# A change to a kernel

A Trainium2 kernel in raw Bass. Each change is traced through the code before it is run; then its result is given, and at the end why.

## The inputs

From the reference program:

~~~python
D_MODEL = 2048
BATCH = 1
SEQ = 256
DEPTH = 1
N_MEM = 256
D_MIX = 2 * D_MODEL
D_SSD = D_MIX // 2
D_SC = D_MIX - D_SSD
SSD_HEADDIM = 64
SSD_HEADS = D_SSD // SSD_HEADDIM
SSD_GROUPS = 4
SSD_STATE = 128
SSD_CONV = 4
SSD_CHUNK = 256
D_XBC = D_SSD + 2 * SSD_GROUPS * SSD_STATE
DT_MIN = 1e-3
DT_MAX = 1e-1
SC_CONV = 3
SC_GROUPS = 16
XA_HEADS = 4
XA_HEADDIM = 128
D_XA = XA_HEADS * XA_HEADDIM
D_FF = ((8 * D_MODEL + 3 * 256 - 1) // (3 * 256)) * 256
NORM_EPS = 1e-5
D_IN_PROJ = D_SSD + D_XBC + SSD_HEADS + 3 * D_SC
IN_SPLITS = [D_SSD,
             D_SSD + D_XBC,
             D_SSD + D_XBC + SSD_HEADS,
             D_SSD + D_XBC + SSD_HEADS + D_SC,
             D_SSD + D_XBC + SSD_HEADS + 2 * D_SC]
D_MIX_2 = D_MODEL
D_POOL = D_MIX_2 // 4
D_HYENA = 3 * D_MIX_2 // 8
D_GMLP = D_MIX_2 - D_POOL - D_HYENA
POOL_WINDOWS = (2, 4, 8, 16)
N_POOL_GROUPS = len(POOL_WINDOWS)
POOL_GROUP_DIM = D_POOL // N_POOL_GROUPS
HYENA_GROUP_DIM = 128
CHUNK = 128
def setup_inputs(seed=0):
    out = dict(first_inputs(seed))
    for name, value in second_inputs(seed + 1).items():
        if name != "x":
            out[name + "_2"] = value
    return out
def setup_inputs(seed=0):
    import zlib
    import numpy as np
    out = dict(_drawn_inputs(seed))
    spreads = {}
    factors = {'ssd_conv_b': 3.171,
     'd_skip': 6.956,
     'ssd_norm': 4.543,
     'sc_norm': 4.616,
     'mem_norm': 8.0,
     'norm_xa': 8.0,
     'norm_ffn': 4.46,
     'pool_b_2': 6.734,
     'hy_short_b_2': 8.0,
     'hy_filt_freq1_2': 8.0,
     'hy_filt_freq2_2': 23.059,
     'gm_ln_g_2': 3.082,
     'gm_ln_b_2': 8.0,
     'ffn_conv_b_2': 5.179,
     'norm_ffn_2': 3.046}
    for name, (base, spread) in spreads.items():
        noise = np.random.default_rng([zlib.crc32(name.encode()), seed]).standard_normal(out[name].shape)
        drawn = base * np.exp(spread * noise) if base else spread * noise
        out[name] = __import__('jax').numpy.asarray(drawn.astype(out[name].dtype))
    for name, factor in factors.items():
        out[name] = (out[name] * factor).astype(out[name].dtype)
    return out
~~~

## The kernel

This version passes the check below. Parts that the changes do not touch are left out, as marked.

~~~python
import concourse.bass as bass
from concourse import mybir
F32 = mybir.dt.float32
F32R = mybir.dt.float32r
ALU = mybir.AluOpType
ACT = mybir.ActivationFunctionType
AX = mybir.AxisListType
D = 2048
FT = 44
UN = 1024
NRAW = 4
NW = 4
AHEAD = 3
SC = 128.0 ** -0.5
PARAMS = [
    ("norm_mix", 16), ("conv_w", 96), ("conv_b", 24), ("ssd_norm", 16), ("d_skip", 16),
    ("sc_w", 48), ("sc_norm", 16), ("mem_norm", 16), ("norm_xa", 16), ("norm_ffn", 16),
    ("norm_final", 16), ("norm_mix_2", 16), ("pool_b", 4), ("pool_scale", 4), ("hy_w", 54),
    ("hy_b", 18), ("hy_skip", 6), ("norm_ffn_2", 16), ("fc_w", 264), ("fc_b", 88),
    ("dt_bias", 1), ("a_log", 1), ("f_b1", 1), ("f_fr1", 1), ("f_b2", 1),
    ("f_fr2", 1), ("rcnt", 64),
]
POFF = {}
# ... lines 24 to 27 left out
NPAR = _o
MAP = {}
# ... lines 30 to 35 left out
NWORDS = _o
class Col:
    def __init__(self, n, kind, i, src, c, groups, X, w, kn, ph, pair):
        self.n, self.kind, self.i, self.src, self.c = n, kind, i, src, c
        self.groups, self.X, self.w, self.kn, self.ph = groups, X, w, kn, ph
        self.pair = n % 2 if pair is None else pair
        self.before = None
class Waits:
    def __init__(self, e):
        self.e, self.passed = e, {}
    def wait_ge(self, sem, n):
        if self.passed.get(id(sem), 0) < n:
            self.e.wait_ge(sem, n)
            self.passed[id(sem)] = n
EVAC = ("k", "u", "c", "b", "bc", "xs", "z", "q", "gate", "up", "hv", "hx1", "hx0", "pool", "gu")
CONV = {"c": 3, "bc": 4, "xs": 4, "hv": 3, "hx1": 3, "hx0": 3, "gate2": 3, "up2": 3}
def columns():
    cols, units = [], []
    def add(kind, i, src, c, groups, X, ph, w=256, kn=4, pair=None, run=True):
        col = Col(len(cols), kind, i, src, c, list(groups), X, w, kn, ph, pair)
        col.before = ([None] + [d for d in cols if d.pair == col.pair])[-1]
        cols.append(col)
        if run:
            units.extend((col, g) for g in col.groups)
        return col
# ... lines 61 to 119 left out
    def turned(kind, chunk, wd, ph):
        for c in range(4):
            add(kind, c, wd, c, [k // 2 for k in chunk[::2]], "F1", ph, w=512, kn=2, pair=c if c > 1 else None)
    ffn(0, 2, "w_gate", "w_up", "w_down", 3)
    for kind, base, n in (("hv", 8, 3), ("hx1", 5, 3), ("gv", 14, 0), ("hx0", 2, 3), ("pool", 0, 2), ("gu", 11, 3)):
# ... lines 125 to 136 left out
        col.first, col.last = mine[0], mine[-1]
    return cols, units
COLS, UNITS = columns()
NU = len(UNITS)
def of(kind):
    return [c for c in COLS if c.kind == kind]
def convs(col):
    return CONV.get(col.kind + "2" if col.kind in ("gate", "up") and col.ph == 4 else col.kind, 0)
# ... lines 145 to 172 left out
EVN, CVN, RTN, RDN, PREV = tables()
U_OSC = [[c for c in COLS if c.src == "w_osc"][7].last, [c for c in COLS if c.src == "w_osc"][-1].last]
U_OSSD = [c for c in COLS if c.src == "w_ossd"][-1].last
U_X1 = [max(c.last for c in COLS if c.X == "1" and c.ph == ph) for ph in range(5)]
U_O = [c for c in COLS if c.src == "w_o"][-1].last
U_V = of("v")[0].last
U_O0 = [c for c in COLS if c.src == "w_o"][0].first
U_DOWN = [[c for c in COLS if c.src == w] for w in ("w_down", "w_down_2")]
U_OUT2 = [c for c in COLS if c.src == "w_out_2"][-1].last
SSD0 = {}
def slot_reader(f, kt):
    if kt < 16:
        return U_O if f == 0 else U_OUT2
    return [c for c in U_DOWN[f] if c.groups[0] * c.kn <= kt - 16 < (c.groups[-1] + 1) * c.kn][-1].last
def schedule():
    at = {}
    def put(s, piece, i):
        at.setdefault(s, []).append((piece, i))
# ... lines 191 to 205 left out
    def root(step, ni, d=(0, 1, 1, 2)):
        put(step, "nfin", ni)
        put(step + d[0], "nroot", ni)
        put(step + d[1], "nfinb", ni)
        put(step + d[2], "nbc", ni)
        put(step + d[3], "ntr", ni)
        put(step + d[3] + 1, "nrs", ni)
    root(10, 0)
    for st in range(2):
# ... lines 215 to 223 left out
    for c in COLS:
# ... lines 225 to 373 left out
        if c.kind == "hv" and c.i == 0:
            put(c.first, "bload", 0)
        if c.kind == "hx1":
            put(e + 3, "zmul", c)
# ... lines 378 to 402 left out
        if c.kind == "pool":
            if c.i == 0:
                for n in range(3):
                    put(c.first + (13, 17, 25)[n], "hout", n)
                    put(c.first + (14, 18, 26)[n], "houth", n)
            for i in range(2):
                put(e + 2 + i, "pool0", 2 * c.i + i)
                put(e + 5 + i, "pool1", 2 * c.i + i)
                put(e + 6 + i, "pool2", 2 * c.i + i)
        if c.kind == "gu":
            put(e + 2, "ugelu", c)
            put(e + 3, "umul", c)
            put(e + 4, "umulh", c)
    for step in at:
        at[step].sort(key=lambda p: (p[0] not in ("ev", "res", "resn", "ores", "vcopy", "vgelu", "nrs", "nrs2") and p != ("nadd", 0)) + (p[0] == "ssd3"))
    return at
ONE = [(k, 0, m) for k in range(8) for m in range(2)]
EVEN = [(k, i, m) for k in range(4) for i in range(2) for m in range(2)]
HEAD = ([(k, i, m) for m in range(2) for k in range(2) for i in range(2)] + [(2, i, m) for m in range(2) for i in range(2)] +
        EVEN[12:])
TWOS = [(k, i, m) for k in range(4) for m in range(2) for i in range(2)]
OTHER = {"nmm", "nmm2", "ntr", "ntr2", "snt", "bmm", "dt5", "cbm", "ssd0", "ssd3", "sn0", "fz1m", "fz2m", "fhm", "fkm", "ztm", "zfm", "zim",
         "gmm", "pool1", "att0", "att3", "htr"}
def unit_orders():
    broken = {s + 1: {piece for piece, i in PLAN[s]} & OTHER for s in STEPS if s >= 0}
    starts = sorted({0, *(s for s, other in broken.items() if other and s < NU),
                     *(u for u in range(1, NU) if UNITS[u - 1][0].src in ("w_v", "w_o", "w_down_2", "w_gv1") and
                       UNITS[u][0].src != UNITS[u - 1][0].src)})
    order = []
    for a, b in zip(starts, starts[1:] + [NU]):
        if broken.get(a, set()) - {"bmm", "fhm"}:
            order += [TWOS if q == 0 else HEAD if q % 4 == 1 else EVEN for q in range(b - a)]
        else:
            order += [HEAD if q % 4 == 0 else EVEN for q in range(b - a)]
    order[0] = EVEN
    return order
PLAN = schedule()
STEPS = sorted(PLAN)
ORDER = unit_orders()
XCH = ((0, 1), (1, 2), (2, 4), (4, 8), (8, 12), (12, 16))
def halves(u):
    return 4 * u + 4 if u < 2 else u + 7
def program(nc, T_):
    guards = []
    def sem(name):
        g = nc.semaphore(name)
        guards.append(g)
        return g.__enter__()
    BASE = (nc.sbuf_base + 31) // 32 * 32
    slab = nc.sbuf_tensor("slab", [128, NWORDS + 8], F32)
    slab.__enter__()
    def at(name, words, dt=F32, base=None):
        return nc.alloc_sbuf_tensor_at(name, [128, words], dt, offset=4 * MAP[base or name] + BASE)
    hT = at("hT", 4096)
    X1 = at("X1", 8192, F32R)
    XG = at("XG", 8192, F32R)
    Gf = at("Gf", 8192, F32, base="XG")
    raw = at("raw", NRAW * UN)
    wh = at("wh", NW * UN, F32R)
    wl = at("wl", NW * UN, F32R)
    par = at("par", NPAR)
    ident = at("ident", 128)
    ones = at("ones", 128)
    gg = at("gg", 16)
    Tt = at("T", 13 * 256)
    Rt = at("R", 6 * 264)
    RS = at("RS", 512)
    A = at("A", 13824)
    XM = at("XM", 13824, F32R, base="A")
    pguards = [nc.psum_tensor(f"ps{i}", [128, 512], F32) for i in range(8)]
    banks = [g.__enter__() for g in pguards]
    d_raw = [sem(f"d_raw{i}") for i in range(NRAW)]
    d_x = [sem(f"d_x{i}") for i in range(len(XCH))]
    d_part = [sem(f"d_part{i}") for i in range(4)]
    d_par0, d_par, d_ident, d_mask, d_f1, d_f2, d_b2 = (sem("d_" + n) for n in ("par0", "par", "ident", "mask", "f1", "f2", "b2"))
    d_out = [sem(f"d_out{i}") for i in range(3)]
    hi, lo, mm, mm0, mmv = sem("hi"), sem("lo"), sem("mm"), sem("mm0"), sem("mmv")
    evA, evD, evS, cvA, cvV = (sem(n) for n in ("evA", "evD", "evS", "cvA", "cvV"))
    rA, rD, rP = sem("rA"), sem("rD"), sem("rP")
    mh, ml, x1h, x1l = sem("mh"), sem("ml"), sem("x1h"), sem("x1l")
    bsh, bsl, yh, yl, oh, ol, ph, pl, poh, pol, hoh, hol, guh, gul = (sem(n) for n in (
        "bsh", "bsl", "yh", "yl", "oh", "ol", "ph", "pl", "poh", "pol", "hoh", "hol", "guh", "gul"))
    sq, acc, fold, nmm, nsq, nv = (sem(n) for n in ("sq", "acc", "fold", "nmm", "nsq", "nv"))
    sq2, acc2, fold2, nmm2, fA, fv, hA, hP = (sem(n) for n in ("sq2", "acc2", "fold2", "nmm2", "fA", "fv", "hA", "hP"))
    s_ones, s_pad, s_gg, vc = (sem(n) for n in ("ones", "pad", "gg", "vc"))
    d_tok, tsq, nbc, ntr, nrs = [sem(f"d_tok{i}") for i in range(2)], sem("tsq"), sem("nbc"), sem("ntr"), sem("nrs")
    snb, snt, snc = (sem(n) for n in ("snb", "snt", "snc"))
    cG, bG, bsq, bsqV, gn, brA, br = (sem(n) for n in ("cG", "bG", "bsq", "bsqV", "gn", "brA", "br"))
    dtA, dtV, dtP, xbc, cb, cbv, zs = (sem(n) for n in ("dtA", "dtV", "dtP", "xbc", "cb", "cbv", "zs"))
    d_acs, d_bb = sem("d_acs"), [sem(f"d_bb{i}") for i in range(3)]
    sT, sx, sR, sE, sMg, sMv, sY, s4, s5, sS, s6 = (sem(n) for n in (
        "sT", "sx", "sR", "sE", "sMg", "sMv", "sY", "s4", "s5", "sS", "s6"))
    snm, snA, snv, yv = (sem(n) for n in ("snm", "snA", "snv", "yv"))
    qk, sm, dv, ex, pt, ptc, pv = (sem(n) for n in ("qk", "sm", "dv", "ex", "pt", "ptc", "pv"))
    gs, pr = sem("gs"), sem("pr")
    fP, fV, fl, fsA, fsV = sem("fP"), sem("fV"), sem("fl"), sem("fsA"), sem("fsV")
# ... lines 499 to 503 left out
    def P(name, i=0, p=128):
        return par[0:p, POFF[name] + i:POFF[name] + i + 1]
    def a_(off, n, p=128):
        return A[0:p, off:off + n]
    def tile(i, n=1):
        return Tt[:, 256 * i:256 * (i + n)]
    def EVb(c, i=0, n=1):
        return tile(2 * (c.n % 2) + i, n)
    def Sb(c, i=0, n=1):
        return tile(4 + 2 * (c.n % 2) + i, n)
    def Rb(c, i):
        k = 2 * (c.n % 2) + i
        return Rt[:, 264 * k:264 * k + 264]
    def hp(q, st):
        return hT[:, 1024 * q + 512 * st:1024 * q + 512 * st + 512]
    def ocol(a, st, n=1):
        return vT[:, 160 + a + st:160 + a + st + n]
    gfin = lambda q: a_(4096 + 512 * q, 512)
    def bank(c, i):
        return banks[2 * c.pair + i]
    def dx(k):
        return d_x[[k < b for a, b in XCH].index(True)]
    def hk(k, n=1):
        return hT[:, k * 256:(k + n) * 256]
    def Xhi(X, k):
        return X[:, k * 512:k * 512 + 256]
    def Xlo(X, k):
        return X[:, k * 512 + 256:k * 512 + 512]
    def rsb(ni):
        i = (ni + 1) % 2
        return RS[:, 256 * i:256 * i + 256]
    memT = a_(8192, 4096)
    tok = lambda st: a_(4096 + 2048 * st, 2048)
    MORD = (0, 1, 2, 3, 12, 13, 14, 15, 4, 5, 6, 7, 8, 9, 10, 11)
    kT = lambda i: a_(12288 + 256 * i, 256)
    vv = lambda mt: Gf[:, 2048 + 512 * mt:2560 + 512 * mt]
    VC = of("v")[0]
# ... lines 541 to 544 left out
    XS = lambda j: a_(2048 + 256 * (j % 8), 256)
    ZS = lambda j: a_(4096 + 256 * (j % 8), 256)
    BT = lambda g: a_(6144 + 256 * g, 256)
    CT = lambda g: a_(7168 + 256 * g, 256)
# ... lines 549 to 557 left out
    acs_dram = nc.dram_tensor("acs_rows", (16, 512), F32).ap()
    sacc = lambda g: tile(8 + g % 2)
    srs = lambda g: Rt[:, 264 * (4 + g % 2) + 3:264 * (4 + g % 2) + 259]
    vT = tile(12)
    qT = lambda hd: Gf[:, 3072 + 256 * hd:3328 + 256 * hd]
    Pp = lambda hd: Gf[:, 4096 + 512 * hd:4608 + 512 * hd]
    PT = lambda hd: Gf[:, 6144 + 512 * hd:6656 + 512 * hd]
    st_ = lambda hd, st, i: a_(13312 + 16 * hd + 8 * st + i, 1)
    KS = a_(0, 3072).rearrange("p (m c) -> p m c", m=4)
# ... lines 567 to 584 left out
    def norm_of(c):
        return 1 if c.kind == "k" else c.ph + 1 if c.ph else 0
    def ev_done(c):
        if c.kind == "r":
            return rP, RTN[c.n]
        if c.kind == "rn":
            return (acc2, c.i) if c.i < 7 else (nmm2, 1)
        return evD, EVN[c.n]
    def s_done(c):
        n = 2 * c.i + 2
        if c.kind == "rn":
            return (acc, 7 * c.ph + c.i) if c.i < 7 else (nmm, c.ph + 1)
        return {"c": (cG, n), "b": (bG, n), "bc": (xbc, n), "xs": (xbc, n + 8), "gate": (pr, n), "up": (pl, n),
                "hx1": (zm, n), "pool": (pV, 7 * n), "gu": (gul, n)}[c.kind]
    def xtile(c, k):
        if c.X == "M":
            return XM, k, ml, MORD.index(k) + 1
        if c.X == "1":
            return X1, k, x1l, 16 * c.ph + k + 1
        if c.X == "S":
            return XG, k, bsl, k + 1
        if c.X == "Y":
            return XG, k, yl, k + 1
        if c.X == "O":
            return XG, k, ol, k + 1
        if c.X == "Z":
            return (XG, k, *((pol, k + 1) if k < 4 else (hol, k - 3) if k < 10 else (gul, k - 9)))
        return XG, k % 16, pl, FT * int(c.X[1]) + k + 1
    def ev_out(c, i):
        if c.kind == "k":
            return kT(2 * c.i + i)
        if c.kind == "u":
            return Uo[i]
        if c.kind == "z":
            return ZS(2 * c.i + i)
        if c.kind == "q":
            return qT(2 * c.i + i)
        if c.kind != "c" and convs(c):
            return Rb(c, i)[:, 3:259]
        return Sb(c, i)
    def conv_out(c, i):
        if c.kind == "c":
            return Co[i]
        if c.kind == "hv":
            return zT(2 * c.i + i)
        if c.kind == "hx0":
            return x0(2 * c.i + i)
        return Sb(c, i)
    def conv_of(c, i):
        n = 2 * c.i + i
        return {"c": (1, "sc_w", 16, n, None), "bc": (0, "conv_w", 24, 16 + n, "conv_b"), "xs": (0, "conv_w", 24, n, "conv_b"),
                "hv": (2, "hy_w", 18, 12 + n, "hy_b"), "hx1": (2, "hy_w", 18, 6 + n, "hy_b"), "hx0": (2, "hy_w", 18, n, "hy_b"),
                "gate": (2, "fc_w", 88, n - 44, "fc_b"), "up": (2, "fc_w", 88, n, "fc_b")}[c.kind]
    def col_of(ni, a, n=2):
        return vT[:, 64 + 8 * ni + a:64 + 8 * ni + a + n]
    def col2(a):
        return vT[:, 112 + a:114 + a]
    def cols_sn(g, a):
        return vT[:, 120 + 8 * g + a:122 + 8 * g + a]
    def sbank(g):
        return banks[7 if g == 3 else 6]
    def sn_at(g, n):
        if g < 2:
            return 5 * g + n
        return 9 + g if n == 1 else 11 + 4 * (g - 2) + n
    def nbank(ni):
        return banks[4 if ni in (2, 4, 5) else 6]
    def spread(ni):
        return tile(8 if ni == 0 else 10 if ni == 1 else 9)
    def norm_gain(ph, k):
        if ph == 3:
            return gg[:, k:k + 1]
        return P({1: "norm_xa", 2: "norm_ffn", 4: "norm_ffn_2"}[ph], k)
    def sq_of(ni, p, c):
        if p == 0:
            return tile(8, 2)
        return Sb(c, 0, 2) if c else tile(4 + 2 * (p % 2), 2)
    def no(ni):
        return ni - (ni > 1)
    RN = {c.ph + 1: [d for d in COLS if d.kind == "rn" and d.ph == c.ph] for c in of("rn")}
    MEAN = 1.0 / D
    EPS = [1e-5, 1e-5, 1e-5, 1e-5, 1e-5, 1e-6, 1e-6]
    def sync(e):
        w = Waits(e)
        def load(u):
            col, g = UNITS[u]
            r = u % NRAW
            if u >= NRAW:
                w.wait_ge(lo, halves(u - NRAW))
            e.dma_start(raw[:, r * UN:(r + 1) * UN], T_[col.src][col.c, g]).then_inc(d_raw[r], 16)
        def loadx(n):
            a, b = XCH[n]
            e.dma_start(hT[:, 256 * a:256 * b], T_["xT"][:, 256 * a:256 * b]).then_inc(d_x[n], 16)
        col, g = UNITS[0]
        for n, (a, b) in enumerate(((0, 256), (256, 512), (512, 1024))):
            e.dma_start(raw[:, a:b], T_[col.src][col.c, g][:, a:b]).then_inc(d_part[n], 16)
        loadx(2)
        w.wait_ge(d_part[0], 16)
# ... lines 683 to 686 left out
        for s in STEPS:
            for piece, i in PLAN[s]:
                if piece == "split" and i + NRAW < NU:
                    load(i + NRAW)
                    if i in (2, 3):
                        loadx(2 + i)
# ... lines 693 to 696 left out
                if piece == "split0" and i in (3, 7):
                    load(NRAW + i // 4)
                if piece == "tload":
                    e.dma_start(tok(i), T_["mtok"][:, 2048 * i:2048 * i + 2048]).then_inc(d_tok[i], 16)
                if piece == "mload":
                    w.wait_ge(sY, 16)
# ... lines 703 to 713 left out
                if piece == "fload":
                    w.wait_ge(ol, 4)
                    w.wait_ge(mm, U_O + 1)
                    for dst, name in ((feat, "feat"), (w1, "f_w1"), (w2, "f_w2"), (w3[0:64, :], "f_w3"), (w3[64:128, :], "f_w3")):
                        e.dma_start(dst, T_[name]).then_inc(d_f1, 16)
                    for dst, name in ((Fm, "dftF"), (dec, "decay")):
                        e.dma_start(dst, T_[name]).then_inc(d_f2, 16)
                if piece == "gload":
                    w.wait_ge(mm, U_OUT2 + 1)
                    e.dma_start(a_(4096, 2048), T_["gfin"].to_broadcast([128, 2048])).then_inc(d_b2, 16)
                if piece == "bload":
                    w.wait_ge(fl, 6)
                    w.wait_ge(fV, 35)
                    w.wait_ge(mm, U_DOWN[0][-1].last + 1)
                    for dst, name in ((IF, "dftI"), (ws, "gm_ws"), (bs, "gm_bs"), (wp, "pool_w"), (gain2, "gm_gb")):
                        e.dma_start(dst, T_[name]).then_inc(d_b2, 16)
        for st, waits, a, b in ((0, ((outA, 2),), 0, 2), (0, ((outV, 2),), 2, 4), (1, ((outV, 3),), 2, 3), (1, ((outA, 3),), 0, 1),
                                (1, ((outV, 4),), 3, 4)):
# ... lines 732 to 738 left out
    def tensor(e):
        w = Waits(e)
        w.wait_ge(s_ones, 1)
        for n in range(9):
            e.matmul(banks[7][:, 0:128], ones[:, :], ones[:, :], start=True, stop=True)
        def unit(u, tiles=range(8), halves_=(0, 1)):
            c, g = UNITS[u]
            if u == c.first and c.src == "w_o" and c.i in (1, 2):
                w.wait_ge(ol, 2 * c.i)
            elif u == c.first and c.before:
                p = c.before
                if p.kind == "v":
                    w.wait_ge(vc, 2 * p.i + 2)
                elif p.kind == "gv":
                    w.wait_ge(vg_s, 2 * p.i + 2)
                elif p.kind == "dt":
                    w.wait_ge(dtV, 1)
                elif p.kind in ("r", "rn"):
                    w.wait_ge(rD, RDN[p.n])
                elif p.kind in ("o", "on"):
                    if p.c < 2:
                        w.wait_ge(rD, RDN[p.n])
                else:
                    w.wait_ge(evD, EVN[p.n])
            if u > 1:
                w.wait_ge(lo, halves(u))
            st, sp = u == c.first, u == c.last
            if c.src == "w_gv1":
                for kk in range(c.kn):
                    X, kx, s, n = xtile(c, g * c.kn + kk)
                    w.wait_ge(s, n)
                    x = X[:, kx * 512:(kx + 1) * 512]
                    b0 = (u % NW) * UN + kk * c.w
                    W1, W2 = wh[:, b0:b0 + 256], wl[:, b0:b0 + 256]
                    for i in range(2):
                        xh, xl = x[:, i * 128:i * 128 + 128], x[:, 256 + i * 128:384 + i * 128]
# ... lines 775 to 777 left out
            elif c.w == 512:
                goes = c.kind != "gv" and c.c > 1
                for kk in range(c.kn):
                    X, kx, s, n = xtile(c, g * c.kn + kk)
                    w.wait_ge(s, n)
                    b0 = (u % NW) * UN + kk * 512
                    for i in halves_:
                        xh, xl = (X[:, kx * 512 + o + 128 * i:kx * 512 + o + 128 * i + 128] for o in (0, 256))
                        e.matmul(bank(c, i)[:, :], xh, wh[:, b0:b0 + 512], start=not goes and st and kk == 0, stop=False)
                        e.matmul(bank(c, i)[:, :], xh, wl[:, b0:b0 + 512], start=False, stop=False)
                        t = e.matmul(bank(c, i)[:, :], xl, wh[:, b0:b0 + 512], start=False,
                                     stop=sp and kk == c.kn - 1 and (not goes or c.kind == "on"))
                if u == NU - 1 and halves_[-1] == 0:
                    t.then_inc(mm0, 1)
                if u == U_V and halves_[-1] == 0:
                    t.then_inc(mmv, 1)
            elif c.src == "w_o":
                for kk in [k for k in tiles if k < 4]:
                    X, kx, s, n = xtile(c, kk)
                    w.wait_ge(s, n)
                    xh, xl = X[:, kx * 512:kx * 512 + 256], X[:, kx * 512 + 256:kx * 512 + 512]
                    for i in range(2):
                        b0 = (u % NW) * UN + kk * 256 + 128 * i
                        e.matmul(bank(c, i)[:, 0:256], wh[:, b0:b0 + 128], xh, start=kk == 0, stop=False)
                        e.matmul(bank(c, i)[:, 0:256], wh[:, b0:b0 + 128], xl, start=False, stop=False)
                        t = e.matmul(bank(c, i)[:, 0:256], wl[:, b0:b0 + 128], xh, start=False, stop=kk == 3)
            else:
                order = ONE if c.w == 128 else ORDER[u]
                for kk, i, low in order:
                    X, kx, s, n = xtile(c, g * c.kn + kk)
                    if u < 2:
                        w.wait_ge(lo, 4 * u + kk + 1)
                    w.wait_ge(s, n)
                    b0 = (u % NW) * UN + kk * c.w + 128 * i
                    if low:
                        t = e.matmul(bank(c, i)[:, 0:256], wl[:, b0:b0 + 128], X[:, kx * 512:kx * 512 + 256], start=False,
                                     stop=sp and kk == c.kn - 1)
                    else:
                        e.matmul(bank(c, i)[:, :], wh[:, b0:b0 + 128], X[:, kx * 512:kx * 512 + 512], start=st and kk == 0,
                                 stop=False)
            if tiles[-1] >= c.kn - 1 and halves_[-1] == 1:
                t.then_inc(mm, 1)
        def values(i, mt):
            w.wait_ge(ptc, i + 1)
            w.wait_ge(vc, mt + 1)
            t = e.matmul(banks[4 + i][:, 0:256], vv(mt)[:, 128 * i:128 * i + 128], PT(i)[:, 256 * mt:256 * mt + 256],
                         start=(mt == 0), stop=(mt == 1))
            if mt:
                t.then_inc(pv, 1)
        def turn(dst, src, n=128, p=128):
            return e.transpose(dst, src, ident[0:p, 0:p])
        for s in STEPS:
            if s == U_O0:
# ... lines 831 to 836 left out
                unit(s + 1, range(2, 4))
            elif s == U_V - 1:
                for mt in range(2):
                    unit(s, halves_=(mt,))
                    unit(s + 1, halves_=(mt,))
            elif s == NU - 4:
                for st in range(2):
                    for u in range(NU - 4, NU):
                        unit(u, halves_=(st,))
            elif 0 <= s < NU - 4 and s not in (U_V, U_O0 + 1):
                unit(s)
            for piece, i in PLAN[s]:
                if piece == "nmm":
# ... lines 850 to 859 left out
                    for st in range(2):
                        t = e.matmul(b[:, st:st + 1], a7[:, 128 * st:128 * st + 128], ones[:, 0:1], start=True, stop=True)
                    t.then_inc(nmm, 1)
                if piece == "nmm2":
# ... lines 864 to 866 left out
                    for st in range(2):
                        t = e.matmul(b[:, st:st + 1], a7[:, 128 * st:128 * st + 128], ones[:, 0:1], start=True, stop=True)
                    t.then_inc(nmm2, 1)
                if piece == "ntr":
# ... lines 871 to 1050 left out
    def scalar(e):
        w = Waits(e)
        def copy(out, in_, scale=1.0):
            return e.activation(out, in_, ACT.Copy, scale=scale)
        e.dma_start(par[:, 0:16], T_["par"][:, 0:16]).then_inc(d_par0, 16)
        w.wait_ge(s_ones, 1)
        copy(a_(11392, 1), ones[:, 0:1])
        for n in range(2):
            a, b = XCH[n]
            e.dma_start(hT[:, 256 * a:256 * b], T_["xT"][:, 256 * a:256 * b]).then_inc(d_x[n], 16)
        for s in STEPS:
            for piece, i in PLAN[s]:
                if piece == "split0":
                    w.wait_ge(*((d_part[min(i, 2)], 16) if i < 4 else (d_raw[1], 16)))
                    copy(wh[:, 256 * i:256 * i + 256], raw[:, 256 * i:256 * i + 256]).then_inc(hi, 1)
                if piece == "split":
                    r, b = i % NRAW, i % NW
                    w.wait_ge(d_raw[r], 16 * (i // NRAW + (r > 0)))
                    if i >= NW:
                        w.wait_ge(mm, i - NW + 1)
                    copy(wh[:, b * UN:(b + 1) * UN], raw[:, r * UN:(r + 1) * UN]).then_inc(hi, 1)
                if piece == "mgain":
                    for k in MORD[i:i + 2]:
                        w.wait_ge(d_part[k // 4], 32 if k < 12 else 16)
                        if 4 <= k < 12:
                            w.wait_ge(yl, 16)
                        copy(Xhi(XM, k), memT[:, k * 256:(k + 1) * 256], P("mem_norm", k)).then_inc(mh, 1)
                if piece == "xgain":
                    w.wait_ge(d_par0, 16)
                    w.wait_ge(dx(i), 16)
                    copy(Xhi(X1, i), hk(i), P("norm_mix", i)).then_inc(x1h, 1)
                if piece == "gain":
                    for n in range(2):
                        k = 2 * i.i + n
                        w.wait_ge(rD, RDN[i.n] - 1 + n)
                        w.wait_ge(mm, U_X1[i.ph - 1] + 1)
                        if i.ph == 3:
                            w.wait_ge(s_gg, 1)
                        copy(Xhi(X1, k), hk(k), norm_gain(i.ph, k)).then_inc(x1h, 1)
                if piece == "tsq":
                    w.wait_ge(d_tok[i], 16)
                    e.activation(tok(i), tok(i), ACT.Square, accum_out=col_of(1, 6 + i, 1)).then_inc(tsq, 1)
                if piece == "nsq":
                    ni, p = i
# ... lines 1095 to 1125 left out
                if piece == "nbc":
# ... lines 1127 to 1129 left out
                    for st in range(2):
                        t = copy(spread(i)[:, 128 * st:128 * st + 128], ones[:, :], col_of(i, 4 + st, 1))
                    t.then_inc(nbc, 1)
                if piece == "nrs":
# ... lines 1134 to 1139 left out
                if piece == "nbc2":
                    w.wait_ge(fv, 8)
                    for st in range(2):
                        t = copy(tile(11)[:, 128 * st:128 * st + 128], ones[:, :], col2(6)[:, st:st + 1])
                    t.then_inc(fA, 1)
                if piece == "nrs2":
                    w.wait_ge(nmm2, 2)
                    w.wait_ge(evS, EVN[[c for c in COLS if c.src == "w_up"][-1].n])
                    copy(rsb(3), banks[5][:, 256:512]).then_inc(fA, 1)
                if piece == "hscale":
# ... lines 1150 to 1159 left out
                if piece == "osq":
                    for st in range(2):
# ... lines 1162 to 1164 left out
                        else:
                            w.wait_ge(mm, i.last + 1)
                            src = bank(i, st)[:, :]
                        if i.c:
                            w.wait_ge(sq, 39 + 2 * i.c + st)
                        e.activation(tile(8 + 2 * st, 2), src, ACT.Square, accum_out=ocol(2 * i.c, st)).then_inc(sq, 1)
                if piece == "opre":
                    w.wait_ge(s_ones, 1)
                    w.wait_ge(nv, 30)
                    e.activation(vT[:, 8:9], ones[:, 0:1], ACT.Sqrt)
                if piece == "ofin":
                    for st in range(2):
                        w.wait_ge(*((mm, NU) if st else (mm0, 1)))
                        w.wait_ge(sq, 45 + st)
                        e.activation(tile(8 + 2 * st, 2), bank(i, st)[:, :], ACT.Square, accum_out=ocol(6, st)).then_inc(sq, 1)
                        w.wait_ge(sq, 47 + st)
                        w.wait_ge(fv, 11)
                        e.activation(ocol(12, st), ocol(6, st), ACT.Sqrt, bias=ocol(8, st), scale=MEAN).then_inc(nsq, 1)
                        for q in range(2):
                            w.wait_ge(og, 2 * q + st + 1)
                            w.wait_ge(nv, 35 + 5 * st)
                            copy(a_(2048 * st + 512 * q, 512), hp(q, st), ocol(14, st)).then_inc(outA, 1)
                    w.wait_ge(outA, 4)
                    e.dma_start(T_["out"][:, 2560:3072], a_(2560, 512)).then_inc(d_out[2], 16)
                if piece == "vcopy":
                    w.wait_ge(*((mm, U_V + 1) if i else (mmv, 1)))
                    w.wait_ge(nv, 10)
                    copy(vv(i), bank(VC, i)[:, :], col_of(1, 4 + i, 1)).then_inc(vc, 1)
                if piece in ("ev", "res"):
                    w.wait_ge(mm, i.last + 1)
                    if PREV["EV", i.n]:
                        w.wait_ge(*ev_done(PREV["EV", i.n]))
                    for n in range(2):
                        copy(EVb(i, n), bank(i, n)[:, 256:512]).then_inc(evA if piece == "ev" else rA, 1)
                if piece == "conv":
# ... lines 1200 to 1212 left out
                if piece == "bsq":
# ... lines 1214 to 1219 left out
                    if j == 0:
                        copy(onesr, ones[:, :])
                    copy(gsh, gsq).then_inc(bsq, 1)
                if piece == "brsa":
# ... lines 1224 to 1232 left out
                if piece == "dt0":
                    w.wait_ge(mm, i.last + 1)
                    copy(dtb[1], bank(i, 0)[0:32, 256:512]).then_inc(dtA, 1)
                if piece == "dt1":
# ... lines 1237 to 1297 left out
                if piece == "snb":
                    w.wait_ge(snv, sn_at(i, 5))
                    for st in range(2):
                        t = copy(sacc(i)[:, 128 * st:128 * st + 128], ones[:, :], cols_sn(i, 4)[:, st:st + 1])
                    t.then_inc(snb, 1)
                if piece == "snc":
                    w.wait_ge(snt, i + 1)
                    if i > 1:
                        w.wait_ge(yv, 4 * (i - 1))
                    else:
                        w.wait_ge(s_pad, 1)
                    copy(srs(i), sbank(i)[:, 256:512]).then_inc(snc, 1)
                if piece == "sn2h":
                    g, n = i
                    w.wait_ge(mm, U_OSC[g // 2] + 1)
                    for k in (4 * g + 2 * n, 4 * g + 2 * n + 1):
                        w.wait_ge(yv, k + 1)
                        copy(Xhi(XG, k), XS(k)).then_inc(yh, 1)
                if piece == "att1":
                    for st in range(2):
# ... lines 1318 to 1323 left out
                if piece == "att6":
                    w.wait_ge(pv, i + 1)
                    w.wait_ge(mm, U_OSSD + 1)
                    copy(Xhi(XG, i), banks[4 + i][:, 0:256]).then_inc(oh, 1)
                if piece == "gsilu":
# ... lines 1329 to 1334 left out
                if piece == "prodh":
                    for n in range(2):
                        kt = 2 * i.i + n
                        f, k = divmod(kt, FT)
                        w.wait_ge(pr, kt + 1)
                        w.wait_ge(mm, slot_reader(f, k) + 1)
                        copy(Xhi(XG, k % 16), Sb(i, n)).then_inc(ph, 1)
                if piece == "fw3":
# ... lines 1343 to 1367 left out
                if piece == "zt":
                    c, st = i // 2, i % 2
                    w.wait_ge(zP, i + 1)
                    w.wait_ge(mm, U_DOWN[0][-1].last + 1)
                    copy(zth[:, 768 * st + 384 * c:768 * st + 384 * c + 384], banks[4 + i][:, 0:384]).then_inc(zA, 1)
                if piece == "zf" and i % 2 == 0:
# ... lines 1374 to 1381 left out
                if piece == "vgelu":
                    w.wait_ge(mm, i.last + 1)
                    w.wait_ge(fv, 8)
                    for st in range(2):
# ... lines 1386 to 1405 left out
    def vector(e):
        w = Waits(e)
        def tt(out, a, b, op):
            return e.tensor_tensor(out, a, b, op)
        def ts(out, a, s1, s2, op0, op1=None):
            return e.tensor_scalar(out, a, s1, s2, op0, op1) if op1 is not None else e.tensor_scalar(out, a, s1, s2, op0)
        def stt(out, a, s1, b, op0, op1):
            return e.scalar_tensor_tensor(out, a, s1, b, op0, op1)
        for s in STEPS:
            for piece, i in PLAN[s]:
                if piece == "split0":
                    q = slice(256 * i, 256 * i + 256)
                    w.wait_ge(hi, i + 1)
                    tt(wl[:, q], raw[:, q], wh[:, q].bitcast(F32), ALU.subtract).then_inc(lo, 1)
                if piece == "split":
                    r, b = i % NRAW, i % NW
                    w.wait_ge(hi, halves(i))
                    tt(wl[:, b * UN:(b + 1) * UN], raw[:, r * UN:(r + 1) * UN], wh[:, b * UN:(b + 1) * UN].bitcast(F32),
                       ALU.subtract).then_inc(lo, 1)
                if piece == "mgainl":
                    for k in MORD[i:i + 2]:
                        w.wait_ge(mh, MORD.index(k) + 1)
                        stt(Xlo(XM, k), memT[:, k * 256:(k + 1) * 256], P("mem_norm", k), Xhi(XM, k).bitcast(F32),
                            ALU.mult, ALU.subtract).then_inc(ml, 1)
# ... lines 1430 to 1456 left out
                if piece == "nfin":
                    if i == 1:
                        w.wait_ge(tsq, 2)
                    else:
                        w.wait_ge(nmm, no(i) + 1)
                    ts(col_of(i, 0), col_of(i, 6) if i == 1 else nbank(i)[:, 0:2], MEAN, EPS[i], ALU.mult, ALU.add).then_inc(nv, 1)
                if piece == "nfinb":
# ... lines 1464 to 1472 left out
                    if i == 0:
                        w.wait_ge(d_par, 16)
                        tt(gg[:, :], par[:, POFF["norm_final"]:POFF["norm_final"] + 16],
                           par[:, POFF["norm_mix_2"]:POFF["norm_mix_2"] + 16], ALU.mult).then_inc(s_gg, 1)
                if piece == "nfin2":
                    v, r1 = col2(0), col_of(4, 4)
# ... lines 1479 to 1497 left out
                if piece == "ev":
                    c = i
                    for n in range(2):
# ... lines 1501 to 1509 left out
                                w.wait_ge(bsl, 16)
                        elif c.kind == "k":
                            w.wait_ge(sY, 16)
                        elif c.kind == "q":
                            w.wait_ge(mm, U_OSSD + 1)
                        elif c.kind != "c" and convs(c):
                            if PREV["R", c.n]:
                                w.wait_ge(cvV, CVN[PREV["R", c.n].n])
                            else:
                                w.wait_ge(s_pad, 1)
                        elif c.kind not in ("k", "u") and PREV["S", c.n]:
                            w.wait_ge(*s_done(PREV["S", c.n]))
                        tt(ev_out(c, n), bank(c, n)[:, 0:256], EVb(c, n), ALU.add).then_inc(evD, 1)
                if piece == "evs":
                    c = i
                    for n in range(2):
                        if norm_of(c) == 4:
                            w.wait_ge(fA, 3)
                        else:
# ... lines 1529 to 1531 left out
                if piece in ("conv", "conv2"):
# ... lines 1533 to 1535 left out
                    for t in (2,) if piece == "conv2" else (1,) if late else range(1, taps):
                        for n in range(2):
                            off, wn, nch, ch, bn = conv_of(c, n)
                            w.wait_ge(cvA, 2 * [d.n for d in COLS if convs(d)].index(c.n) + n + 1)
                            if t > 1:
                                w.wait_ge(cvV, CVN[c.n] - 2 * (taps - t) + n - 1)
# ... lines 1542 to 1556 left out
                            w.wait_ge(hP, k + 1)
                        else:
                            w.wait_ge(x1l, 16 * c.ph + k + 1)
                            w.wait_ge(sq, 8 * c.ph + k // 2 + 1)
                        tt(hk(k), hk(k), bank(c, n)[:, 0:256], ALU.add).then_inc(rD, 1)
                if piece == "resn":
                    c = i
                    if c.last == NU - 1:
                        for n in range(2):
                            w.wait_ge(*((mm, NU) if n else (mm0, 1)))
                            k = 14 + n
                            w.wait_ge(rP, RTN[PREV["h", c.n, n].n] - 1 + n)
                            for m in range(2):
                                if m:
                                    w.wait_ge(rD, RDN[c.n] - 3 + 2 * n)
                                tt(hk(k), hk(k), bank(c, n)[:, 256 * m:256 * m + 256], ALU.add).then_inc(rD, 1)
                        continue
                    w.wait_ge(mm, c.last + 1)
                    for m in range(1 if c.src == "w_o" else 2):
                        for n in range(2):
# ... lines 1577 to 1790 left out
                if piece == "bload":
                    w.wait_ge(fV, 35)
                    w.wait_ge(fl, 6)
                    e.memset(cones, 1.0).then_inc(s_gg, 1)
                if piece == "zmul":
                    for n in range(2):
# ... lines 1797 to 1896 left out
                if piece == "pool0":
# ... lines 1898 to 1902 left out
                    w.wait_ge(evS, EVN[c.n] - 1 + g % 2)
                    w.wait_ge(s_gg, 2)
                    w.wait_ge(fA, 3)
                    e.tensor_tensor_scan(ce[:, 9:265], cones, s_, 0.0, ALU.mult, ALU.add).then_inc(pV, 1)
# ... lines 1907 to 1921 left out
                if piece == "ores":
                    c = i
                    w.wait_ge(mm, c.last + 1)
                    for st in range(2):
                        p = [d for d in U_DOWN[1] if d.c == c.c and d.n < c.n]
# ... lines 1927 to 1956 left out
                        w.wait_ge(nv, t0 + 4)
                        stt(y, u, 1.5, y, ALU.add, ALU.mult).then_inc(nv, 1)
                        w.wait_ge(nv, t0 + 5)
                        w.wait_ge(og, 5 + st)
                        ts(a_(2048 * st + 1024, 512), hp(2, st), y, None, ALU.mult).then_inc(outV, 1)
                        stt(a_(2048 * st + 1536, 512), bank(i, st)[:, :], y, gfin(3), ALU.mult, ALU.mult).then_inc(outV, 1)
    def gpsimd(e):
        w = Waits(e)
        e.memset(ones[:, :], 1.0).then_inc(s_ones, 1)
        e.memset(Rt[:, :], 0.0).then_inc(s_pad, 1)
        def add(out, a, b, op=ALU.add):
            return e.tensor_tensor(out, a, b, op)
        for s in STEPS:
            for piece, i in PLAN[s]:
                if piece == "nsq" and 0 < i[1] < 7:
                    ni, p = i
                    c = RN[ni][p] if ni else None
                    a0 = sq_of(ni, 0, None)
                    w.wait_ge(sq, 8 * no(ni) + p + 1)
                    w.wait_ge(acc, 7 * no(ni) + p - 1)
                    add(a0, a0, sq_of(ni, p, c)).then_inc(acc, 1)
                    if p == 6:
                        w.wait_ge(acc, 7 * no(ni) + 6)
                        add(a0[:, 0:256], a0[:, 0:256], a0[:, 256:512]).then_inc(acc, 1)
# ... lines 1981 to 1988 left out
                if piece == "hscale":
                    w.wait_ge(hA, i + 1)
                    w.wait_ge(nrs, 5)
                    add(hk(i), hk(i), rsb(4), ALU.mult).then_inc(hP, 1)
                if piece == "cmul":
                    p = PREV["R", i.n]
                    if p:
                        w.wait_ge(cvV, CVN[p.n])
                    else:
                        w.wait_ge(s_pad, 1)
                    for n in range(2):
                        w.wait_ge(evS, EVN[i.n] - 1 + n)
                        add(Rb(i, n)[:, 3:259], Sb(i, n), Uo[n], ALU.mult).then_inc(cG, 1)
                if piece == "bmul":
                    for n in range(2):
                        w.wait_ge(evS, EVN[i.n] - 1 + n)
                        w.wait_ge(cvV, CVN[COLS[i.n - 1].n] - 1 + n)
                        if i.i:
                            w.wait_ge(bsl, 2 * i.i)
# ... lines 2008 to 2049 left out
def kernel(**inputs):
# ... lines 2051 to 2055 left out
    I = {k: np.asarray(v) for k, v in inputs.items()}
    def pack(w, n=256, k=4):
        r, c = w.shape
        return np.ascontiguousarray(w.reshape(r // (128 * k), k, 128, c // n, n).transpose(3, 0, 2, 1, 4)).reshape(
            c // n, r // (128 * k), 128, k * n)
    def cols(v):
        return v.reshape(-1, 128).T
    def taps(w):
        return w.reshape(-1, 128).T
    def pad(v):
        o = np.zeros((128, 1), f)
        o[:v.shape[0], 0] = v
        return o
# ... lines 2069 to 2083 left out
    arr["w_out_2"] = pack(I["w_out_2"][0])
    arr["w_gate_2"] = pack(I["ffn_w_up_2"][0][:, 0:5632])
    arr["w_val_2"] = pack(I["ffn_w_up_2"][0][:, 5632:])
    arr["w_down_2"] = pack(I["ffn_w_down_2"][0], 512, 2)
    arr["gfin"] = np.ascontiguousarray(I["norm_final_2"]).reshape(1, 2048)
    def fm(x):
        return np.ascontiguousarray(x.T.reshape(-1, 128, 256).transpose(1, 0, 2)).reshape(128, -1)
# ... lines 2091 to 2100 left out
    P = {
# ... lines 2102 to 2110 left out
        "f_b2": pad(np.tile(I["hy_filt_b2_2"][0], 2)), "f_fr2": pad(np.tile(I["hy_filt_freq2_2"][0], 2)),
# ... lines 2112 to 2120 left out
    E, O = ang[0:128], ang[128:256]
    def rows(m, k):
        return np.ascontiguousarray(m.astype(f).reshape(k, 128, -1).transpose(1, 0, 2)).reshape(128, -1)
# ... lines 2124 to 2132 left out
    arr["f_w2"] = np.tile(arr["f_w2"], (1, 2))
# ... lines 2134 to 2139 left out
    T_ = {k: nc.dram_tensor(f"in_{k}", v.shape, mybir.dt.from_np(v.dtype), kind="ExternalInput").ap() for k, v in arr.items()}
    T_["out"] = nc.dram_tensor("out_0", (128, 4096), F32, kind="ExternalOutput").ap()
# ... lines 2142 to 2146 left out
~~~

## The check

Each version is built for the chip and then run in the instruction-level simulator with its race detector on. The run must end, and the outputs must be finite and agree with the reference within bounds. A version can fail by a data race, a semaphore race, a deadlock, NaN or inf, wrong values, a read of memory that it has not written, or a refusal by the build. The simulator fills memory that was never written with NaN and refuses most reads of bytes that still belong to an earlier tile.

## Change 1, to the kernel above

~~~diff
--- before.py
+++ after.py
@@ -440,8 +440,17 @@
 STEPS = sorted(PLAN)
 ORDER = unit_orders()
 XCH = ((0, 1), (1, 2), (2, 4), (4, 8), (8, 12), (12, 16))
+ADDED = [u for u in range(next(c for c in COLS if c.src == "w_gate_2").first, NU - 12) if u % 4 == 2]
 def halves(u):
     return 4 * u + 4 if u < 2 else u + 7
+def subtracted(u):
+    return halves(u) - len([k for k in ADDED if k <= u])
+def low_part(w, lo, d_lo, u):
+    if u in ADDED:
+        k = ADDED.index(u)
+        w.wait_ge(d_lo[k % 2], 16 * (k // 2 + 2))
+    else:
+        w.wait_ge(lo, subtracted(u))
 def program(nc, T_):
     guards = []
     def sem(name):
@@ -460,6 +469,7 @@
     raw = at("raw", NRAW * UN)
     wh = at("wh", NW * UN, F32R)
     wl = at("wl", NW * UN, F32R)
+    wlf = at("wlf", NW * UN, base="wl")
     par = at("par", NPAR)
     ident = at("ident", 128)
     ones = at("ones", 128)
@@ -486,6 +496,7 @@
     sq2, acc2, fold2, nmm2, fA, fv, hA, hP = (sem(n) for n in ("sq2", "acc2", "fold2", "nmm2", "fA", "fv", "hA", "hP"))
     s_ones, s_pad, s_gg, vc = (sem(n) for n in ("ones", "pad", "gg", "vc"))
     d_tok, tsq, nbc, ntr, nrs = [sem(f"d_tok{i}") for i in range(2)], sem("tsq"), sem("nbc"), sem("ntr"), sem("nrs")
+    neg, d_lo = tsq, d_tok
     snb, snt, snc = (sem(n) for n in ("snb", "snt", "snc"))
     cG, bG, bsq, bsqV, gn, brA, br = (sem(n) for n in ("cG", "bG", "bsq", "bsqV", "gn", "brA", "br"))
     dtA, dtV, dtP, xbc, cb, cbv, zs = (sem(n) for n in ("dtA", "dtV", "dtP", "xbc", "cb", "cbv", "zs"))
@@ -670,7 +681,7 @@
             col, g = UNITS[u]
             r = u % NRAW
             if u >= NRAW:
-                w.wait_ge(lo, halves(u - NRAW))
+                low_part(w, lo, d_lo, u - NRAW)
             e.dma_start(raw[:, r * UN:(r + 1) * UN], T_[col.src][col.c, g]).then_inc(d_raw[r], 16)
         def loadx(n):
             a, b = XCH[n]
@@ -761,7 +772,7 @@
                 else:
                     w.wait_ge(evD, EVN[p.n])
             if u > 1:
-                w.wait_ge(lo, halves(u))
+                low_part(w, lo, d_lo, u)
             st, sp = u == c.first, u == c.last
             if c.src == "w_gv1":
                 for kk in range(c.kn):
@@ -1069,6 +1080,8 @@
                     if i >= NW:
                         w.wait_ge(mm, i - NW + 1)
                     copy(wh[:, b * UN:(b + 1) * UN], raw[:, r * UN:(r + 1) * UN]).then_inc(hi, 1)
+                    if i in ADDED:
+                        copy(wl[:, b * UN:(b + 1) * UN], raw[:, r * UN:(r + 1) * UN], -1.0).then_inc(neg, 1)
                 if piece == "mgain":
                     for k in MORD[i:i + 2]:
                         w.wait_ge(d_part[k // 4], 32 if k < 12 else 16)
@@ -1417,7 +1430,7 @@
                     q = slice(256 * i, 256 * i + 256)
                     w.wait_ge(hi, i + 1)
                     tt(wl[:, q], raw[:, q], wh[:, q].bitcast(F32), ALU.subtract).then_inc(lo, 1)
-                if piece == "split":
+                if piece == "split" and i not in ADDED:
                     r, b = i % NRAW, i % NW
                     w.wait_ge(hi, halves(i))
                     tt(wl[:, b * UN:(b + 1) * UN], raw[:, r * UN:(r + 1) * UN], wh[:, b * UN:(b + 1) * UN].bitcast(F32),
@@ -1968,6 +1981,10 @@
             return e.tensor_tensor(out, a, b, op)
         for s in STEPS:
             for piece, i in PLAN[s]:
+                if piece == "split" and i in ADDED:
+                    r, b, k = i % NRAW, i % NW, ADDED.index(i)
+                    w.wait_ge(neg, k + 3)
+                    e.dma_start(wlf[:, b * UN:(b + 1) * UN], raw[:, r * UN:(r + 1) * UN], accum_op=ALU.add).then_inc(d_lo[k % 2], 16)
                 if piece == "nsq" and 0 < i[1] < 7:
                     ni, p = i
                     c = RN[ni][p] if ni else None
~~~

### Trace

1. The hunks in order.
- `ADDED`, `subtracted`, `low_part`: pick units u with u % 4 == 2 from the first `w_gate_2` unit up to NU - 12, with new target counts for `lo` and targets for `d_lo`.
- `wlf`: an F32 view at the offset of `wl`.
- `neg, d_lo = tsq, d_tok`: reuses one ScalarE semaphore and two DMA semaphores.
- sync `load` and tensor `unit`: wait through `low_part`.
- scalar `split`: an added negated copy from `raw` to `wl`, incrementing `neg`.
- vector `split`: skips units in `ADDED`.
- gpsimd `split`: an accumulating DMA from `raw` into `wlf`, incrementing `d_lo[k % 2]`.

2. `lo` counts. Units 0 and 1 give 8 increments through `split0`; unit 2 makes 9, and `halves(2)` = 9. Each unit in `ADDED` now gives none. If f is the first such unit, `subtracted(f-1)` = f+6, and `subtracted(f+1)` = f+8-1 = f+7. The vector engine has made f+6 at f-1 and f+7 at f+1, so the counts match. For f+3 the target is f+9 and the count is f+9. The last units subtract the full length of `ADDED`, which is also the number skipped. `hi` still rises once for every unit, so `w.wait_ge(hi, halves(i))` keeps its meaning. The counts never fall, so the cache in `Waits` skips none wrongly.

3. `neg` counts. The `tsq` piece runs for the two token halves and gives 2, as `w.wait_ge(tsq, 2)` in `nfin` confirms. The copy for k = 0 makes 3 and the DMA waits for `k + 3` = 3; for k = 30 it waits for 33. All increments come from ScalarE, whose queue is strict FIFO. The value 3 therefore cannot arrive before both token squares and the right copy. The earlier wait for 2 remains satisfied after later increments.

4. `d_lo` counts. Each `d_tok[i]` receives 16 from its `tload`, and `tsq` waits for it. The DMA for k = 0 brings `d_tok[0]` to 32, and the target is 16*(0+2) = 32. For k = 1, `d_tok[1]` reaches 32; for k = 2, `d_tok[0]` reaches 48; for k = 31, `d_tok[1]` needs 16*17 = 272 and gets 16 + 16*16 = 272. Could an incomplete earlier DMA be masked by partial increments of the next on the same semaphore? k and k+2 are 8 units apart. Before the copies for unit u+8, ScalarE waits `mm >= u+5`, which includes unit u+4, and so unit u, whose matmuls waited for the DMA. Only one DMA per semaphore is in flight, as the DMA page of the Trainium skill asks. The token load is also complete before the first new one, through `neg >= 3`.

5. Slot reuse in `wl`. Every `ADDED` unit uses slot 2, words 2048 to 3071. The copy for u overwrites the low part of u-4; ahead of it stands `w.wait_ge(mm, i - NW + 1)`, which is `mm >= u-3`, so unit u-4 has been multiplied. Unit u-4 itself waited for `lo` or `d_lo`. After the last added unit, the vector write into slot 2 waits `hi`, whose copy waited `mm`, which followed the DMA. Both handovers are ordered.

6. Slot reuse in `raw`. Its readers for an added unit are the copy to `wh`, the negated copy, and the DMA. `load(u+4)` waits for the full `d_lo` target of u. The DMA waited for `neg`, and the `wh` copy precedes the negated copy in the ScalarE FIFO. The existing `nbc` code likewise increments only on its second copy. The removed vector read needs no replacement wait.

7. Does the tensor engine have `wh` ready? `low_part` waits `d_lo` only. That implies `neg`, and that implies the preceding `wh` copy. The tensor read of `wl` follows 16 increments, so all 128 rows have landed. Read and write by the accumulate are not protected from other accesses, but steps 5 and 6 leave none in the slot.

8. Values. Both ScalarE copies start from the same `raw` and write F32R, with scale 1 and -1. Assuming rounding symmetric in sign, `wl` first holds -hi, and adding raw in fp32 gives raw - hi, the number that the vector subtract produced. The result reaches memory through F32 without an F32R write; is it too wide? The residue of a rounded high part has only the remaining low bits, so little or nothing differs, and the term is a small correction in any case.

9. Operand legality. The DMA is F32 to F32, SBUF to SBUF, [128, 1024], 4096 contiguous bytes per row. The DMA page allows accumulation only from GpSimd, and this one is issued there. The F32 view avoids a cast. ScalarE may write SBUF. The view adds no space. Whether the builder insists that an F32R matmul operand be written only as F32R is not settled by printed lines; `wl` itself does have an F32R writer. Likewise the Trainium skill asks for a dedicated DMA semaphore that is 0 at first DMA use. It is 0 at the token load; whether the later switch to the GpSimd queue is refused is unknown.

10. Deadlock. GpSimd now blocks on `neg` at the `split` of u. ScalarE reaches that copy after `mm >= u-3` and `d_raw`; neither needs the low part of u. `load(u)` needs only the low part of u-4. The tensor engine needs `d_lo` for u only at unit u, after the units that release the copy. All engines walk the same `PLAN` order, so a cycle would need ScalarE, at or before `split`, to wait, directly or through other engines, for a GpSimd piece listed after it. The placement of `split` and parts of the gpsimd lists are left out, so this cannot be enumerated. In the printed pieces, such as `prodh` after `pr` and `umul` before `umulh`, producers appear planned before consumers; no cycle follows.

11. The tail. At NU - 4 the tensor engine interleaves the last four units by halves, but `ADDED` ends before NU - 12, so those use `lo` with `subtracted`. Unit NU-1 needs a split after `mm >= NU-4`, as before.

12. Forecast. No fault follows from the counts or slot orders. The riskiest new access is the accumulating DMA on slot 2 of `wl`; `w.wait_ge(neg, k + 3)` closes its front and the `d_lo` wait in `low_part` its back. Rules about F32R producers or mixed DMA queues on one semaphore, and an unseen GpSimd order, are the remaining risk. The version is expected to pass.

Verdict before the run: it passes the check (chance of passing: 75 in 100).

### Result

The version read memory that it had not written, or went out of bounds.

~~~text
RuntimeError: Attempt to read data for sbuf tensor wlf_56 (id: 14) accessed memory that's potentially conflicting with
  - wl_55 (line 464, 
~~~

## Why change 1 failed

Another version passed the same check. Against the failing version (the hunks that bear on the fault; 11 others are left out):

~~~diff
--- before.py
+++ after.py
@@ -469,7 +469,6 @@
     raw = at("raw", NRAW * UN)
     wh = at("wh", NW * UN, F32R)
     wl = at("wl", NW * UN, F32R)
-    wlf = at("wlf", NW * UN, base="wl")
     par = at("par", NPAR)
     ident = at("ident", 128)
     ones = at("ones", 128)
@@ -1984,7 +1983,7 @@
                 if piece == "split" and i in ADDED:
                     r, b, k = i % NRAW, i % NW, ADDED.index(i)
                     w.wait_ge(neg, k + 3)
-                    e.dma_start(wlf[:, b * UN:(b + 1) * UN], raw[:, r * UN:(r + 1) * UN], accum_op=ALU.add).then_inc(d_lo[k % 2], 16)
+                    e.dma_start(wl[:, b * UN:(b + 1) * UN].bitcast(F32), raw[:, r * UN:(r + 1) * UN], accum_op=ALU.add).then_inc(d_lo[k % 2], 16)
                 if piece == "nsq" and 0 < i[1] < 7:
                     ni, p = i
                     c = RN[ni][p] if ni else None
~~~

The message says that a read of `wlf_56` touched bytes that conflict with `wl_55`. The change makes `wlf = at("wlf", NW * UN, base="wl")`, a second tensor at the offset of `wl`. ScalarE writes the slot under the first name, `copy(wl[:, b * UN:(b + 1) * UN], ..., -1.0).then_inc(neg, 1)`. The GpSimd DMA then names `wlf[...]` as destination with `accum_op=ALU.add`. The DMA page says that an accumulate reads its destination and writes it later, so this is a read under a name whose bytes `wl` owns. The read is most likely that of the first unit in `ADDED`; the cut message names no instruction. The rule comes from the check: it refuses most reads of bytes that still belong to an earlier tile.

The passing version drops `wlf` and passes `wl[...].bitcast(F32)`: one tensor, the same bytes, still an F32 operand. That satisfies the checker's ownership rule and does not alter the data movement.

For this fault only the checker objects. Both names share one offset, and the DMA waits for the negated copy through `w.wait_ge(neg, k + 3)`, so a chip would read the intended bytes (not run on one).

The trace in hindsight. Step 9 went wrong. It treated the F32 view as a matter of casting and space, "The F32 view avoids a cast" and "The view adds no space", and never asked who had written the bytes under the name `wlf`. Step 7 noted that the accumulate reads its destination, but looked only for competing accesses in time. Put together, those two facts lead to the failure: the last write before the read is `copy(wl[...], raw[...], -1.0)`, and earlier units wrote the slot as `wl` too, while the read names `wlf`, and the check states that most reads of bytes belonging to an earlier tile are refused. The vector line `wh[:, q].bitcast(F32)` already showed a view that keeps the tensor's own name.

Step 9 spent its doubt on F32R producers. The passing version still writes `wl` through an F32 DMA, so that is no refusal. Its doubt over the reused token semaphores is not settled by this result. Step 12 is false as well: it judges the accumulating DMA only by the waits before and after it, and leaves the name of its destination out of the remaining risks.

The counts in steps 2 to 5 hold on a recount, and their ordering is sound; they simply do not bear on ownership of bytes.

To carry over. When a change adds a second tensor over an existing one's bytes and an accumulating DMA targets it, count the destination as a read and check under which tensor name those bytes were last written. A `bitcast` of the same tensor keeps the name, a new allocation at the same offset does not.
